# A change to a kernel

A Trainium2 kernel in raw Bass. Each change is traced through the code before it is run; then its result is given, and at the end why.

## The inputs

From the reference program:

~~~python
D_MODEL = 1024
BATCH = 1
SEQ = 256
DEPTH = 2
CHUNK = 64
Q_BLOCK = 128
HEAD_DIM = 64
D_MIX = D_MODEL
A_HEADS = 6
A_LEFT_CHUNKS = 8
A_REL_MAX = 128
A_NUM_REL = CHUNK + A_REL_MAX
B_HEADS = 5
IDX_HEADS = 8
IDX_DIM = 32
TOPK_MAX = 256
C_HEADS = 5
C_Q_RANK = 384
C_KV_RANK = 256
C_NOPE = 64
C_ROPE = 32
C_V = 64
D_FF = 2816
ROPE_THETA = 10000.0
EPS = 1e-6
NEG = -1e30
A_W = A_HEADS * HEAD_DIM
B_W = B_HEADS * HEAD_DIM
C_W = C_HEADS * C_V
IN_SIZES = (A_W, A_W, A_W, B_W, B_W, B_W, IDX_HEADS * IDX_DIM, IDX_DIM, IDX_HEADS,
            C_Q_RANK, C_KV_RANK, C_ROPE)
D_IN = 3 * A_W + 3 * B_W + IDX_HEADS * IDX_DIM + IDX_DIM + IDX_HEADS + C_Q_RANK + C_KV_RANK + C_ROPE
DEPTH_2 = 1
CTX_LEN = 256
GRID_W = 64
ML_WIDTH = D_MODEL // 2
ML_HEADS = 4
ML_HEAD_DIM = ML_WIDTH // ML_HEADS
ML_CHUNK = 128
GLA_WIDTH = D_MODEL - ML_WIDTH
GLA_HEADS = 4
GLA_DV = GLA_WIDTH // GLA_HEADS
GLA_KEY_WIDTH = GLA_WIDTH // 2
GLA_DK = GLA_KEY_WIDTH // GLA_HEADS
GLA_RANK = 16
def setup_inputs(seed=0):
    out = dict(first_inputs(seed))
    for name, value in second_inputs(seed + 1).items():
        if name != "x":
            out[name + "_2"] = value
    return out
def setup_inputs(seed=0):
    import zlib
    import numpy as np
    out = dict(_drawn_inputs(seed))
    spreads = {}
    factors = {'a_rel_bias': 3.405,
     'c_q_norm': 8.0,
     'c_kv_norm': 6.835,
     'ffn2_norm': 3.423,
     'b_mod_2': 2.813,
     'norm1_g_2': 7.836,
     'ml_norm_g_2': 64.0,
     'gla_alpha_b_2': 7.131,
     'gla_norm_g_2': 21.65,
     'norm2_g_2': 52.08,
     'norm_f_g_2': 8.463,
     'ml_conv_w_2': 6.406}
    for name, (base, spread) in spreads.items():
        noise = np.random.default_rng([zlib.crc32(name.encode()), seed]).standard_normal(out[name].shape)
        drawn = base * np.exp(spread * noise) if base else spread * noise
        out[name] = jnp.asarray(drawn.astype(out[name].dtype))
    for name, factor in factors.items():
        out[name] = (out[name] * factor).astype(out[name].dtype)
    return out
~~~

## The kernel

This version passes the check below. Parts that the changes do not touch are left out, as marked.

~~~python
import numpy as np
import concourse.bass as bass
from concourse import mybir
from contextlib import ExitStack
F32 = mybir.dt.float32
U32 = mybir.dt.uint32
F32R = mybir.dt.float32r
ALU = mybir.AluOpType
ACT = mybir.ActivationFunctionType
AX = mybir.AxisListType
NEG = -1e30
LOW = -3e38
EPS = 1e-6
class Signal:
    def __init__(self, sem):
        self.sem, self.n, self.k = sem, 0, 0
    def up(self):
        self.n += 1
        return self.sem, 1
    def last(self):
        return self.sem, self.n
    def next(self):
        self.k += 1
        return self.sem, self.k
# ... lines 25 to 27 left out
    def up(self):
        self.n += 16
        return self.sem, 16
    def next(self):
        self.k += 16
        return self.sem, self.k
# ... lines 34 to 39 left out
class Region:
    def __init__(self, base, at, end):
        self.base, self.at, self.end = base, at, end
    def __call__(self, *shape, parts=128):
        n = int(np.prod(shape))
        assert self.at + n <= self.end, (self.at, n, self.end)
        self.at += n
        return shaped(self.base[0:parts, self.at - n:self.at], shape)
class Tile:
    def __init__(self, n, src, shape, slot, split, stage, freed, after):
        self.n, self.src, self.shape, self.slot, self.split = n, src, shape, slot, split
        self.stage, self.freed, self.after = stage, freed, after
def build(nc, A, out):
    ctx = ExitStack()
    with ctx:
        def sb(name, *shape, dt=F32):
            return ctx.enter_context(nc.sbuf_tensor(name, list(shape), dt))
        def sig(name):
            return Signal(ctx.enter_context(nc.semaphore(name)))
# ... lines 59 to 61 left out
        PB = [BANK_PAIRS[i // 2][:, i % 2 * 512:(i % 2 + 1) * 512] for i in range(8)]
        NS, SLOT, BIGN = 5, 2240, 18468
        with (nc.sbuf_tensor("RAW", [128, NS * SLOT], F32) as RAW, nc.sbuf_tensor("HTF", [128, 8192], F32) as HTF,
              nc.sbuf_tensor("BIG", [128, BIGN], F32) as BIG, nc.sbuf_tensor("HIF", [128, NS * SLOT], F32) as HIF):
# ... lines 66 to 68 left out
        BIGR = sb("BIGR", 128, BIGN, dt=F32R)
        HIGH = sb("HIGH", 128, NS * SLOT, dt=F32R)
        HTH = HTR[:, 0:4096].rearrange("p (k t) -> p k t", k=8)
        HTL = HTR[:, 4096:8192].rearrange("p (k t) -> p k t", k=8)
        X = sb("X", 128, 2, 1024)
        CST = sb("CST", 128, 768)
        IDENT, J, J8 = CST[:, 0:128], CST[:, 128:256], CST[:, 256:384]
        ROPE = CST[:, 384:768].rearrange("p (b n) -> p b n", b=2)
        COLS = sb("COLS", 128, 256)
        MODC = sb("MODC", 128, 64)
        CT = sb("CT", 128, 16)
        SM = sb("SM", 128, 256)
# ... lines 81 to 85 left out
        v_step, s_step = sig("v_step"), sig("s_step")
# ... lines 87 to 90 left out
        MEM = [(RAW, HIGH, LOWS, i * SLOT, i * SLOT) for i in range(NS)] + \
# ... lines 92 to 94 left out
        gate_done, up_done, down_done = sig("gate_done"), sig("up_done"), sig("down_done")
# ... lines 96 to 100 left out
        def plan(src, shape, freed, after, split=True, stage=None, slots=NS):
# ... lines 102 to 107 left out
            raw, high, low, a, c = MEM[i]
# ... lines 109 to 114 left out
        def plan_ffn(i):
            l, which = i // 2, i % 2 + 1
            wg, wu, wd = (A[f"ffn{which}_w_{x}"][l] for x in ("gate", "up", "down"))
            wg = wg.rearrange("(k p) n -> p k n", p=128)
            wu = wu.rearrange("(k p) n -> p k n", p=128)
# ... lines 120 to 178 left out
        FAR_HIGH, FAR_LOW = [], []
        first_of = {i: FFN[i]["gate"][0].n for i in range(4)}
        hi = lo = 0
        for t in TILES:
            ffn_tile = any(t in g for f in FFN for g in (f["gate"], f["up"], f["down"], list(f["mod"].values())))
            ahead = 2 if ffn_tile or any(t is h["out"][3] for h in HYB) else 1
            def loaded(u):
                return all((w.before is None or w.before.after <= t.n) and
                           (w.stage is None or first_of[w.stage] <= t.n) for w in TILES[:u + 1])
            while hi < min(t.n + 2 + ahead, len(TILES)) and loaded(hi):
                hi += 1
            while lo < min(t.n + 1 + ahead, hi):
                lo += 1
            assert lo > t.n
            FAR_HIGH.append(hi)
# ... lines 194 to 207 stand in the diff
                    e.wait_ge(high_done.sem, u.splits)
                    e.tensor_tensor(u.l, u.raw, u.h.bitcast(F32), ALU.subtract).then_inc(*low_done.up())
        def tile_ready(e, t):
            e.wait_ge(low_done.sem, t.splits)
        def mm3(e, o, ls, rs):
            for k, ((lh, ll), (rh, rl)) in enumerate(zip(ls, rs)):
                e.matmul(o, lh, rh, start=k == 0, stop=False)
                e.matmul(o, lh, rl, start=False, stop=False)
                last = e.matmul(o, ll, rh, start=False, stop=k == len(ls) - 1)
            return last
        ROWS, ROWS2 = BIG[:, 7680:7808], BIG[:, 7808:7936]
# ... lines 219 to 222 left out
        nrow = 0
        for name, n in rows:
            COL[name] = nrow
            nrow += n
        def col(name, i):
            c = COL[name] + i
            return COLS[:, c:c + 1]
# ... lines 230 to 240 stand in the diff
                if nd == 1:
                    v = src.rearrange("(a p) -> a p", p=128)
                elif nd == 2:
                    v = src.rearrange("l (a p) -> (l a) p", p=128)
# ... lines 245 to 268 stand in the diff
        def condition_scalar(e):
            e.activation(COLS[:, 192:208], COLS[:, 176:192], ACT.Silu).then_inc(*fn_out.up())
        sq_done, ms_done, rs_done = sig("sq_done"), sig("ms_done"), sig("rs_done")
        hn_v, hn_s = sig("hn_v"), sig("hn_s")
        sqrt_tried = sig("sqrt_tried")
        turned, ht_high, ht_low, ht_shift = sig("turned"), sig("ht_high"), sig("ht_low"), sig("ht_shift")
        SQ, RSTD = SM[:, 64:68], SM[:, 68:70]
# ... lines 276 to 279 left out
        def sqrt_ready(e):
            e.wait_ge(*sqrt_tried.last())
            e.activation(SM[0:1, 70:71], ONES[0:1, 0:1], ACT.Sqrt).then_inc(*sqrt_tried.up())
        def squares_scalar(e, pieces, ready, x_before, hn):
            sqrt_ready(e)
            for b, lo, hi, n in pieces:
                e.wait_ge(ready.sem, x_before + n)
                e.activation(hn[:, b, lo:hi], X[:, b, lo:hi], ACT.Square, scale=1.0 / 32,
                             accum_out=SQ[:, 2 * b + (lo > 0):2 * b + (lo > 0) + 1]).then_inc(*sq_done.up())
        def sqrt_scalar(e, dst):
            e.wait_ge(*ms_done.next())
            e.activation(dst, dst, ACT.Sqrt).then_inc(*rs_done.up())
        counted = {"sq": 0}
        def rstd_vector(e, pieces):
            counted["sq"] += len(pieces)
            e.wait_ge(sq_done.sem, counted["sq"])
            parts = SQ.rearrange("p (b n) -> p n b", n=2)
            e.scalar_tensor_tensor(RSTD, parts[:, 0, :], EPS, parts[:, 1, :], ALU.add, ALU.add).then_inc(*v_step.up())
            e.wait_ge(*v_step.last())
            e.reciprocal(RSTD, RSTD).then_inc(*ms_done.up())
        def rstd_of(e, views, n, dst, junk):
# ... lines 301 to 305 left out
            e.tensor_scalar(dst, dst, 1.0 / n, EPS, ALU.mult, ALU.add).then_inc(*v_step.up())
            e.wait_ge(*v_step.last())
            e.reciprocal(dst, dst).then_inc(*ms_done.up())
        def normed_vector(e, pieces, hn):
            rstd_vector(e, pieces)
            e.wait_ge(*rs_done.next())
# ... lines 312 to 319 stand in the diff
                q = slice(j * 256, (j + 1) * 256)
                e.activation(hn[:, 0, q], X[:, 0, q], ACT.Copy, scale=RSTD[:, 0:1]).then_inc(*hn_s.up())
        def turn_tensor(e, src, banks, x_before=None):
            for kc in range(8):
                if x_before is None and kc % 2 == 0:
                    e.wait_ge(*hn_s.next())
                    e.wait_ge(*hn_v.next())
                elif x_before is not None and kc % 4 == 0:
                    e.wait_ge(x_done.sem, x_before + 3 + kc // 4)
# ... lines 329 to 339 left out
        def turn_scalar(e, gain, banks):
            turn_count["s"] += 1
            for kc in range(8):
                e.wait_ge(turned.sem, 8 * (turn_count["s"] - 1) + kc + 1)
                hd, _, ps = turned_views(kc, banks)
                e.activation(hd, ps, ACT.Copy, scale=1.0 if gain is None else gain(kc)).then_inc(*ht_high.up())
# ... lines 346 to 352 left out
        def turn_shifted_vector(e, gain, shift, banks):
            turn_count["v"] += 1
            for kc in range(9):
# ... lines 356 to 360 left out
                if kc > 0:
                    e.wait_ge(*ht_high.next())
                    hd, ld, _ = turned_views(kc - 1, banks)
# ... lines 364 to 371 left out
        def mm3_arriving(e, groups):
            turn_count["p"] += 1
            ends = []
            for k in range(8):
                e.wait_ge(ht_low.sem, 8 * (turn_count["p"] - 1) + k + 1)
                for o, ls, rs in groups:
                    (lh, ll), (rh, rl) = ls[k], rs[k]
                    e.matmul(o, lh, rh, start=k == 0, stop=False)
                    e.matmul(o, lh, rl, start=False, stop=False)
                    last = e.matmul(o, ll, rh, start=False, stop=k == 7)
                    if k == 7:
                        ends.append(last)
            return ends
        def turned_halves(s):
            return [(HTH[:, k, s], HTL[:, k, s]) for k in range(8)]
        def weight_halves(w, q):
            return [(w.h[:, k, q], w.l[:, k, q]) for k in range(8)]
        HT = [(HTH[:, k, 0:256], HTL[:, k, 0:256]) for k in range(8)]
# ... lines 390 to 394 left out
        F_HN, F_SG, F_PR, F_ACC = reg(2, 1024), reg(3, 256), reg(3, 256), reg(2, 256)
# ... lines 396 to 399 left out
        def ups(f):
            return PB[4 + f % 3 if f else 7][:, 256:512]
# ... lines 402 to 407 left out
        def ffn_tensor(e, i):
# ... lines 409 to 427 left out
            for f in range(22):
                bank = PB[4 + f % 3]
                q = slice((f % 2) * 128, (f % 2 + 1) * 128)
# ... lines 431 to 444 stand in the diff
                    mm3(e, bank[:, x * 256:(x + 1) * 256], weight_halves(w, q), HT).then_inc(*done.up())
                kc = f - 5
                if context and 0 <= kc < 8:
                    e.wait_ge(*(ctx_normed.next() if kc == 0 else ctx_shifted.at(kc)))
                    e.wait_ge(mod_stored.sem, mod_summed.n)
                    for b in range(2):
                        last = e.transpose(PB[7][:, 256 + b * 128:384 + b * 128], CX[:, b, kc * 128:(kc + 1) * 128],
                                           IDENT)
# ... lines 453 to 465 left out
        def ffn_vector(e, i, pieces):
            l, which = i // 2, i % 2 + 1
            base = 22 * i
# ... lines 469 to 474 stand in the diff
            def modulation(t, n, w):
# ... lines 476 to 483 left out
            for f in range(22):
# ... lines 485 to 489 left out
                e.tensor_tensor(F_PR[:, c, :], ups(f), F_SG[:, c, :], ALU.mult).then_inc(*prod_done.up())
# ... lines 491 to 495 left out
                e.tensor_tensor(F_AL[:, c, :], F_PR[:, c, :], F_AH[:, c, :].bitcast(F32),
                                ALU.subtract).then_inc(*halves_done.up())
# ... lines 498 to 519 left out
                if f >= 1 and mods_at(i, f - 1):
                    n, w = mods_at(i, f - 1)
                    e.wait_ge(*mod_summed.next())
                    e.tensor_tensor(MODC[:, 48 * w + 2 * n:48 * w + 2 * n + 2], PB[7][:, 2 * w:2 * w + 2],
                                    COLS[:, 128 + 2 * n:130 + 2 * n], ALU.add).then_inc(*mod_stored.up())
# ... lines 525 to 532 left out
            for b in range(2):
                for h in range(2):
                    e.wait_ge(*(down_done.at(base + 22) if b and h else group_done.next()))
                    xv = X[:, b, h * 512:(h + 1) * 512]
                    e.scalar_tensor_tensor(xv, PB[2 * b + h][:, :], 0.5, xv, ALU.mult, ALU.add).then_inc(*x_done.up())
        def ffn_scalar(e, i, pieces, ready, x_before):
            l, which = i // 2, i % 2 + 1
# ... lines 540 to 546 stand in the diff
            if i == 0:
                condition_scalar(e)
            for f in range(22):
# ... lines 550 to 553 left out
                e.wait_ge(up_done.sem, base + f + 1)
# ... lines 555 to 564 left out
        latent_normed, latent_turned, latent_split = sig("latent_normed"), sig("latent_turned"), sig("latent_split")
        index_roped, index_turned = sig("index_roped"), sig("index_turned")
# ... lines 567 to 573 left out
        att_summed, att_out = sig("att_summed"), sig("att_out")
        ot_turned, ot_high, ot_low = sig("ot_turned"), sig("ot_high"), sig("ot_low")
# ... lines 576 to 589 stand in the diff
        KCV = KC.rearrange("p b (h d) -> p b h d", d=96)
        tmp = Region(BIG, 6160, 6160 + 2048)
        RT, IK = (tmp(640), tmp(640)), tmp(2, 4, 32)
        RT_LATE = (H[:, 0, 2408:3048], H[:, 1, 2408:3048])
        WI = SM[:, 16:32].rearrange("p (b h) -> p b h", b=2)
        M8 = SM[:, 32:48].rearrange("p (b m) -> p b m", b=2)
        FREE = HTF[:, :].rearrange("p (i n) -> p i n", n=512)[:, :, 256:512]
        FREED = HTF[:, :].rearrange("p (i n) -> p i n", n=512)[:, :, 0:256]
        FREEDR = HTR[:, :].rearrange("p (i n) -> p i n", n=512)[:, :, 0:256]
        AQ, AK, CQ, CK = FREE[:, 0:3, :], FREE[:, 3:6, :], FREE[:, 6:11, :], FREE[:, 11:16, :]
        BQ, BK = FREED[:, 0:3, :], FREED[:, 3:6, :]
# ... lines 601 to 619 left out
        for dst, base, w, sc in ((AQ, 0, 384, 0.125), (AK, 384, 384, 1.0), (CQ, 0, 0, float(96 ** -0.5)), (CK, 0, 0, 1.0),
# ... lines 621 to 626 left out
            else:
                src = QC if dst is CQ else KC
                for h0, h1 in ((0, 2), (2, 4), (4, 5)):
                    HEADS.append((dst[0:96, h0:h1, :], [src[:, b, h * 96:(h + 1) * 96]
                                                        for h in range(h0, h1) for b in range(2)], sc))
        HEAD_BANKS = (5, 6, 5, 6, 2, 3, 2, 3, 2, 3, 0, 1, 2, 3)
# ... lines 633 to 646 stand in the diff
        PART = (slice(0, 128), slice(128, 384))
        def score_bank(i):
# ... lines 649 to 660 left out
        for i in range(NP + 1):
            if i + 1 < NP:
                ORDER.append(("score", i + 1))
            ready = pieces_[:3 if i < NP else 4] if i > 6 else []
# ... lines 665 to 674 left out
        def hybrid_tensor(e, l):
# ... lines 676 to 678 left out
            for what, *a in ORDER:
# ... lines 680 to 745 left out
                elif what == "heads":
# ... lines 747 to 754 left out
                    for g in range(*a):
# ... lines 756 to 758 left out
                        for x, src in enumerate(HEADS[g][1]):
                            m = src.shape[1]
                            last = e.transpose(PB[HEAD_BANKS[g]][0:m, x * 128:(x + 1) * 128], src, IDENT)
                        last.then_inc(*heads_turned.up())
                elif what == "score":
                    i = a[0]
# ... lines 765 to 773 stand in the diff
                        e.wait_ge(heads_read.sem, 14 * l + 14)
                        e.wait_ge(selected.sem, l + 1)
                    if i - 2 in TURN_AT:
                        e.wait_ge(ot_low.sem, 8 * l + TURN_AT[i - 2] + 1)
# ... lines 778 to 785 stand in the diff
                    e.wait_ge(att_exp.sem, base + i + 1)
                    if i == 0:
                        e.wait_ge(heads_read.sem, 14 * l + 4)
                    elif i == 1:
# ... lines 790 to 854 left out
        def project_out_vector(e, tiles, gate):
            for j in range(4):
                lows(e, tiles[j])
                for b in range(2):
                    bank = PB[(2 * j + b) % 4][:, 0:256]
# ... lines 860 to 991 left out
        def hybrid_scalar(e, l):
# ... lines 993 to 998 left out
            for what, *a in ORDER:
                if what == "prod":
# ... lines 1001 to 1010 left out
                    e.activation(H[:, b, j * 280:(j + 1) * 280], prod_bank(n), ACT.Copy,
                                 scale=RSTD[:, b:b + 1]).then_inc(*win_read.up())
# ... lines 1013 to 1023 left out
                elif what == "heads":
                    for g in range(*a):
# ... lines 1026 to 1029 left out
                        src = PB[HEAD_BANKS[g]][0:dst.shape[0], 0:dst.shape[1] * 256].rearrange("p (k n) -> p k n", n=256)
                        e.activation(dst, src, ACT.Copy, scale=sc).then_inc(*heads_read.up())
# ... lines 1032 to 1050 left out
                    if m % 2 == 0:
                        highs(e, t["out"][m // 2])
# ... lines 1053 to 1059 stand in the diff
                rope(e, H[:, b, 3048:3080].rearrange("p (n d) -> p n d", d=32), 1, 32, b, 128, RT).then_inc(*p_step.up())
            e.wait_ge(*p_step.last())
# ... lines 1062 to 1067 left out
            e.wait_ge(kv_done.sem, 4 * l + 4)
            for b in range(2):
# ... lines 1070 to 1075 stand in the diff
                x = rope(e, H[:, b, 1152:1792].rearrange("p (n d) -> p n d", d=64), 10, 64, b, 0, RT_LATE)
                x.then_inc(*(b_roped if b else p_step).up())
# ... lines 1078 to 1080 left out
        reg = Region(BIG, 0, BIGN)
        G1, G2 = reg(1024), reg(1024)
# ... lines 1083 to 1086 left out
        reg.at = AT_A + 3084
        QR, KR = Region(BIG, AT_A, AT_A + 1024)(4, 256), Region(BIG, AT_A + 1024, AT_A + 3072)(4, 512)
        QT, KT = reg(4, 256), reg(4, 512)
        AT_K = reg.at
        KTOK = reg(4, 512)
# ... lines 1092 to 1094 left out
        GT = SM[:, 0:64].rearrange("p (b g) -> p b g", b=4)
        spare = Region(RAW, 4 * SLOT, 5 * SLOT)
        BB, GP, GB, DG8 = spare(2, 2, 512), spare(4, 4, 8), spare(16), spare(4, 8, parts=8)
        spare = Region(HIF, 4 * SLOT, 5 * SLOT)
        LA, NAT, DEC = spare(2, 2, 512), spare(4, 5, 8), spare(32)
# ... lines 1100 to 1107 left out
        CS = [rr(4, 129), rr(4, 129)]
# ... lines 1109 to 1132 left out
        def use(name, dst, width, bank, engine=None, parts=128, scale=1.0, heads=False):
# ... lines 1134 to 1136 left out
            src = PB[bank][0:parts, 0:width]
# ... lines 1138 to 1198 left out
        def mixer_tensor(e):
            turn_tensor(e, M_HN, TURN_IN)
            tiles = iter(SECOND["in"])
            def features(name, w, c0, m, nt):
                bank = bank_for(e, name)
# ... lines 1204 to 1206 left out
            def tokens(name, w, c0, m, b):
                bank = bank_for(e, name)
# ... lines 1209 to 1747 left out
        CHUNKS = [[4, 5, 6, 7, 0, 1, 2, 3], [7, 6, 5, 4, 3, 2, 1, 0]]
# ... lines 1749 to 1753 left out
        squares, oo_done, gated = sig("squares"), sig("oo_done"), sig("hg_done")
# ... lines 1755 to 1892 left out
        def gla_scalar(e):
# ... lines 1894 to 1902 left out
            for s, c0 in enumerate((16, 40)):
                for k in range(8):
                    y = e.activation(DGS[s][:, k // 2, (k % 2) * 128:(k % 2 + 1) * 128], IDENT, ACT.Copy,
                                     scale=MODC[:, c0 + k:c0 + k + 1])
# ... lines 1907 to 1917 left out
        TURN_MIX = (4, 5, 4, 5, 4, 5, 6, 7)
# ... lines 1919 to 1926 left out
        def mix_turn_scalar(e, s):
            for kc in range(4 * s, 4 * s + 4):
                e.wait_ge(turned.sem, 8 * turn_count["s"] + kc + 1)
                hd, _, ps = turned_views(kc, TURN_MIX)
# ... lines 1931 to 1983 left out
        diagonal, row_mixed, row_added = sig("diagonal"), sig("row_mixed"), sig("row_added")
        sum_done, y_done = sig("sum_done"), sig("y_done")
        out_sem = arrival("out_sem")
        reg = Region(BIG, 2048, BIGN)
        P_HN, QP = reg(2, 1024), reg(2, 2, 256)
# ... lines 1989 to 2000 left out
        SQUARES = QP.rearrange("p a x n -> p (a x n)")
        ACC = HTF[:, 0:1024]
        MIXED = HTF[:, 1024:2048]
        FNG = HTF[:, 2048:3072]
# ... lines 2005 to 2024 left out
        GATHERS = [(0, 0, j) for j in range(32)]
# ... lines 2026 to 2028 left out
        def by_vector(p, j):
            return p == 7 and j % 2 == 0
        ROW_READ, MIXED_AT, FIRST_ROW = [], [], {}
        mixed = added = 0
        for g, (p, t, j) in enumerate(GATHERS):
            if j == 0:
                FIRST_ROW[p, t] = g
            if t == 0:
                ROW_READ.append(dot_done.at(32 * p + j + 1))
            elif by_vector(p, j):
                added += 1
                ROW_READ.append(row_added.at(added))
            else:
                mixed += 1
# ... lines 2043 to 2048 stand in the diff
            at, step = (8, 1) if p == 1 else (FIRST_ROW[p, 0] - 62, 4)
            PIECES += [("choice", p, n, at + step * n // 4) for n in range(0, 24, 4)]
            PIECES += [("norm", p - 1, 0, at + 7 * step), ("gates", p, 0, at + 8 * step)]
        PIECES.append(("norm", 7, 0, PIECES[-1][3] + 4))
        def peer_tensor(e):
# ... lines 2054 to 2103 left out
            e.wait_ge(score_read.sem, 8)
            for g, (p, t, j) in enumerate(GATHERS):
# ... lines 2106 to 2117 stand in the diff
            for j in range(8):
                lows(e, SECOND["wq"][j])
            e.wait_ge(*ht_low.last())
            for b in range(2):
                q = slice(b * 128, (b + 1) * 128)
# ... lines 2123 to 2191 left out
            def piece():
                kind, p, first, _ = PIECES[state["piece"]]
# ... lines 2194 to 2196 left out
                if kind == "gates":
                    e.wait_ge(*v_step.last())
                    e.tensor_tensor(gw, BS[:, b, h:h + 2, :], BS[:, b, h:h + 2, 0:1].broadcast_to([128, 2, 16]),
                                    ALU.subtract).then_inc(*fn_in.up())
                    return
                if kind == "norm":
                    e.wait_ge(*fn_out.next())
                    e.tensor_reduce(SM[:, 0:2], gw, AX.X, ALU.add).then_inc(*v_step.up())
                    e.wait_ge(*v_step.last())
                    e.reciprocal(SM[:, 8:10], SM[:, 0:2]).then_inc(*v_step.up())
# ... lines 2207 to 2224 left out
            def weights(p):
                b, q = p // 4, slice(32 * (p % 4), 32 * (p % 4) + 32)
                e.wait_ge(gelu_done.sem, p + 1)
                e.wait_ge(*v_step.last())
# ... lines 2229 to 2258 stand in the diff
                    e.wait_ge(keys_in.sem, 32)
                for n in range(23):
# ... lines 2261 to 2265 left out
            for g, (p, t, j) in enumerate(GATHERS):
# ... lines 2267 to 2274 left out
                if t == 0:
# ... lines 2276 to 2278 left out
                    e.tensor_tensor_reduce(out=JKS[:, j % 2, :], in0=row, in1=H2[b], scale=1.0, scalar=0.0, op0=ALU.mult,
                                           op1=ALU.add, accum_out=AV[:, b, c:c + 1]).then_inc(*dot_done.up())
                    if p and j == 0:
                        weights(p - 1)
                    if (p, j) == (1, 0):
                        e.wait_ge(query_done.sem, 8)
                        e.memset(ACC, 0.0).then_inc(*zeroed.up())
                elif by_vector(p, j):
                    e.wait_ge(*arrived)
                    e.wait_ge(*(row_added if j else zeroed).last())
                    e.scalar_tensor_tensor(ACC, row, AV[:, b, c:c + 1], ACC, ALU.mult, ALU.add).then_inc(*row_added.up())
# ... lines 2290 to 2296 left out
        def peer_scalar(e):
# ... lines 2298 to 2321 left out
            for g, (p, t, j) in enumerate(GATHERS):
# ... lines 2323 to 2326 left out
                if t == 1 and not by_vector(p, j):
                    n, c = MIXED_AT[g] - 1, 32 * (p % 4) + j
                    if j < 2:
                        e.wait_ge(weight_done.sem, p + 1)
                    if n > 3:
                        e.wait_ge(row_mixed.sem, n - 3)
# ... lines 2333 to 2342 stand in the diff
                    e.wait_ge(*fn_in.next())
                    e.activation(gw, gw, ACT.Exp).then_inc(*fn_out.up())
        def peer_gpsimd(e):
            tables = A["peer_u_2"][0], A["peer_v_2"][0]
            for g, (p, t, j) in enumerate(GATHERS):
# ... lines 2348 to 2352 left out
                if before_in_place(g) is not None:
                    e.wait_ge(*ROW_READ[before_in_place(g)])
                elif free:
                    e.wait_ge(query_done.sem, free)
                c = 32 * (p % 4) + j
                e.indirect_dma_start(out=place, out_offset=None, in_=tables[t],
# ... lines 2359 to 2365 stand in the diff
                while loaded < upto:
                    t = TILES[loaded]
                    loaded += 1
                    if t.before is not None:
                        e.wait_ge(*t.before.freed)
# ... lines 2371 to 2376 stand in the diff
                e.dma_start(WB, A["c_relw"][l]).then_inc(*bias_in.up())
                load(FFN[2 * l + 1]["up"][1].n)
            e.wait_ge(x_done.sem, X_AFTER["hyb1"])
            e.dma_start(CX, A["ctx_2"].rearrange("o (b p) n -> p (o b) n", p=128)).then_inc(*ctx_in.up())
            e.dma_start(FG, A["final_norm"].partition_broadcast(128)).then_inc(*gain_in.up())
            load(SECOND["in"][3].n)
            e.wait_ge(zeroed.sem, 1)
            e.dma_start(D64, A["c_cst2"][:, 1536:2048]).then_inc(*mixer_in.up())
            for d in range(2):
                e.dma_start(W2[d * 16:(d + 1) * 16, d * 256:(d + 1) * 256], A["gla_lr_w2_2"][0, d]).then_inc(*mixer_in.up())
            e.dma_start(GB, A["ml_gate_b_2"][0].partition_broadcast(128)).then_inc(*mixer_in.up())
            load(SECOND["in"][13].n)
            e.wait_ge(bank_full.sem, USE["GV13"] + 1)
            for x in (MASK, GM):
                i = 0 if x is MASK else 256
                e.dma_start(x, A["c_cst2"][:, i:i + 256].rearrange("p (d t) -> p d t", d=2)).then_inc(*mixer_in.up())
            load(SECOND["wq"][1].n)
            e.wait_ge(out_done.sem, 2)
            e.dma_start(KEYS, A["peer_keys_2"][0].rearrange("h s k q -> k (h s) q")).then_inc(*keys_in.up())
            load(SECOND["wq"][4].n)
            e.wait_ge(copy_s.sem, 6)
            e.dma_start(IO16, A["c_cst2"][:, 2048:2064]).then_inc(*keys_in.up())
            load(len(TILES))
# ... lines 2400 to 2409 stand in the diff
            hybrid_tensor(e, 0)
# ... lines 2411 to 2492 left out
def tensors(nc, inputs):
    arrays, A = {}, {}
# ... lines 2495 to 2501 left out
    for name, a in arrays.items():
        A[name[3:]] = nc.dram_tensor(name, a.shape, mybir.dt.from_np(a.dtype), kind="ExternalInput").ap()
# ... lines 2504 to 2507 left out
def kernel(**inputs):
# ... lines 2509 to 2511 left out
    arrays, A = tensors(nc, inputs)
# ... lines 2513 to 2516 left out
~~~

## The check

Each version is built for the chip and then run in the instruction-level simulator with its race detector on. The run must end, and the outputs must be finite and agree with the reference within bounds. A version can fail by a data race, a semaphore race, a deadlock, NaN or inf, wrong values, a read of memory that it has not written, or a refusal by the build. The simulator fills memory that was never written with NaN and refuses most reads of bytes that still belong to an earlier tile. The race detector takes semaphore waits and drains, with what follows from them, as order. Queue order serves between TensorE's matmuls and transposes, except in the row-tile case below; on another engine it does not order a compute instruction's write after an earlier compute instruction's read, whatever the distance. It also counts as data races, when nothing orders them, two engines on one PSUM bank and 32-partition quadrant, reads included; two matmuls from different row tiles of one tiling mode into one bank and quadrant; and two Pool instructions in which different Q7 cores both read or both write the same 16 partitions, the cores being counted from each operand's start partition. A wait on an engine's compute instruction covers its earlier compute instructions. Most reads of SBUF or PSUM bytes last written under another tensor's name are refused, padding included.

## Change 1, to the kernel above

~~~diff
--- before.py
+++ after.py
@@ -194,14 +194,18 @@
             FAR_LOW.append(lo)
         made = {"high": 0, "low": 0}
         def highs(e, t):
-            while made["high"] < FAR_HIGH[t.n]:
+            highs_upto(e, FAR_HIGH[t.n])
+        def highs_upto(e, n):
+            while made["high"] < n:
                 u = TILES[made["high"]]
                 made["high"] += 1
                 if u.split:
                     e.wait_ge(slot_in[u.slot].sem, 16 * u.visit)
                     e.activation(u.h, u.raw, ACT.Copy).then_inc(*high_done.up())
         def lows(e, t):
-            while made["low"] < FAR_LOW[t.n]:
+            lows_upto(e, FAR_LOW[t.n])
+        def lows_upto(e, n):
+            while made["low"] < n:
                 u = TILES[made["low"]]
                 made["low"] += 1
                 if u.split:
@@ -230,11 +234,6 @@
         cst_in, x_in = arrival("cst_in"), arrival("x_in")
         rows_turned, cols_done, ones_done = sig("rows_turned"), sig("cols_done"), sig("ones_done")
         def setup_scalar(e):
-            e.wait_ge(*ones_done.next())
-        fn_in, fn_out = sig("fn_in"), sig("fn_out")
-        def setup_sync(e):
-            e.dma_start(X[:, :, :], A["x"].rearrange("o (b p) n -> p (o b) n", p=128)).then_inc(*x_in.up())
-            e.dma_start(CST[:, 0:768], A["c_cst"]).then_inc(*cst_in.up())
             for name, n in rows:
                 src = A[name]
                 nd = len(src.shape)
@@ -245,24 +244,31 @@
                 else:
                     v = src.rearrange("l k (a p) -> (l k a) p", p=128)
                 e.dma_start(ROWS[COL[name]:COL[name] + n, :], v).then_inc(*cst_in.up())
+            e.wait_ge(*ones_done.next())
+        fn_in, fn_out = sig("fn_in"), sig("fn_out")
+        def setup_sync(e, load):
+            e.dma_start(X[:, :, :], A["x"].rearrange("o (b p) n -> p (o b) n", p=128)).then_inc(*x_in.up())
+            e.dma_start(CST[:, 0:768], A["c_cst"]).then_inc(*cst_in.up())
             e.dma_start(ROWS2[0:48, :], A["b_mod_2"].rearrange("l (a p) -> (l a) p", p=128)).then_inc(*cst_in.up())
             e.dma_start(ROWS2[48:56, :], A["c_2"].rearrange("l (a p) -> (l a) p", p=128)).then_inc(*cst_in.up())
             e.dma_start(ROWS2[56:64, :], A["c_ctx_2"].rearrange("(a p) -> a p", p=128)).then_inc(*cst_in.up())
             e.dma_start(FREE[96:98, 6:16, :], A["c_mask"]).then_inc(*cst_in.up())
+            load(2)
         N_CST = 16 * (1 + len(rows) + 4)
         def setup_tensor(e):
             e.wait_ge(cst_in.sem, N_CST)
-            e.transpose(PB[0][:, 0:nrow], ROWS[0:nrow, :], IDENT[0:nrow, 0:nrow])
-            e.transpose(PB[1][:, 0:64], ROWS2[0:64, :], IDENT[0:64, 0:64]).then_inc(*rows_turned.up())
+            e.transpose(PB[4][:, 0:nrow], ROWS[0:nrow, :], IDENT[0:nrow, 0:nrow])
+            e.transpose(PB[7][:, 0:64], ROWS2[0:64, :], IDENT[0:64, 0:64]).then_inc(*rows_turned.up())
         def setup_vector(e):
             e.memset(ONES[:, :], 1.0).then_inc(*ones_done.up())
             e.memset(NROW[:, :], NEG)
             e.memset(HALF[:, :], 0.0).then_inc(*v_step.up())
             e.wait_ge(*v_step.last())
             e.memset(HALF[:, 0:64], 1.0)
+        def columns_vector(e):
             e.wait_ge(*rows_turned.next())
-            e.tensor_copy(COLS[:, 0:nrow], PB[0][:, 0:nrow])
-            e.tensor_copy(COLS[:, 128:192], PB[1][:, 0:64]).then_inc(*cols_done.up())
+            e.tensor_copy(COLS[:, 0:nrow], PB[4][:, 0:nrow])
+            e.tensor_copy(COLS[:, 128:192], PB[7][:, 0:64]).then_inc(*cols_done.up())
         def condition_vector(e):
             e.wait_ge(*fn_out.next())
             e.tensor_copy(CT[:, :], COLS[:, 192:208]).then_inc(*v_step.up())
@@ -312,8 +318,9 @@
             for j in range(4):
                 q = slice(j * 256, (j + 1) * 256)
                 e.tensor_scalar(hn[:, 1, q], X[:, 1, q], RSTD[:, 1:2], None, ALU.mult).then_inc(*hn_v.up())
-        def normed_scalar(e, pieces, ready, x_before, hn):
+        def normed_scalar(e, pieces, ready, x_before, hn, halves=0):
             squares_scalar(e, pieces, ready, x_before, hn)
+            highs_upto(e, halves)
             sqrt_scalar(e, RSTD)
             e.wait_ge(*rs_done.last())
             for j in range(4):
@@ -431,14 +438,22 @@
                 if f >= 3:
                     e.wait_ge(prod_done.sem, base + f - 2)
                 wg, wu = (FFN[i][kind][f // 2] for kind in ("gate", "up"))
-                if f == 0:
+                if f == 0 and i == 0:
+                    tile_ready(e, wg)
+                    mm3_arriving(e, [(bank[:, 0:256], weight_halves(wg, q), HT)])[0].then_inc(*gate_done.up())
+                    second = slice(128, 256)
+                    mm3(e, PB[5][:, 0:256], weight_halves(wg, second), HT).then_inc(*gate_done.up())
+                    tile_ready(e, wu)
+                    mm3(e, ups(0), weight_halves(wu, q), HT).then_inc(*up_done.up())
+                    mm3(e, PB[5][:, 256:512], weight_halves(wu, second), HT).then_inc(*up_done.up())
+                elif f == 0:
                     tile_ready(e, wg)
                     tile_ready(e, wu)
                     ends = mm3_arriving(e, [(o, weight_halves(w, q), HT) for o, w in ((bank[:, 0:256], wg), (ups(0), wu))])
                     ends[0].then_inc(*gate_done.up())
                     ends[1].then_inc(*up_done.up())
                 for x, (w, done) in enumerate(((wg, gate_done), (wu, up_done))):
-                    if f == 0:
+                    if f == 0 or (i, f) == (0, 1):
                         continue
                     if f % 2 == 0:
                         tile_ready(e, w)
@@ -469,6 +484,9 @@
             context = i == 3
             name = f"ffn{which}_norm"
             normed_vector(e, pieces, F_HN)
+            if i == 0:
+                columns_vector(e)
+                lows_upto(e, 1)
             turn_vector(e, lambda kc: col(name, l * 8 + kc), TURN_FFN)
             if i == 0:
                 condition_vector(e)
@@ -540,7 +558,7 @@
             base = 22 * i
             context = i == 3
             name = f"ffn{which}_norm"
-            normed_scalar(e, pieces, ready, x_before, F_HN)
+            normed_scalar(e, pieces, ready, x_before, F_HN, 0 if i else 1)
             if i == 0:
                 e.wait_ge(*cols_done.next())
             turn_scalar(e, lambda kc: col(name, l * 8 + kc), TURN_FFN)
@@ -576,14 +594,22 @@
         bias_in, bias_masked = arrival("bias_in"), sig("bias_masked")
         c = Region(BIG, 0, BIGN)
         H, O, WB = c(2, 3080), c(2, 1024), c(6, 256)
+        WB_AT = c.at - 6 * 256
         H_HN = O
         LTH, LTL = Region(BIGR, c.at, BIGN)(5, 256), Region(BIGR, c.at + 1280, BIGN)(5, 256)
         lt = Region(BIG, c.at, c.at + 2560)
-        SCR, WRK, SEL, TMP = lt(2, 256), lt(2, 256), lt(2, 256), lt(2, 256)
+        SCR, WRK, SEL, TMP = (lt(2, 256) for _ in range(4))
+        SEL = Region(BIGR, c.at + 1024, c.at + 1536)(2, 256)
         c.at += 2560
+        LN_AT = c.at
         LN = c(2, 640)
         QC, KV, KC = c(2, 480), c(2, 640), c(2, 480)
         INDEX = c(768)
+        BIAS_LOW = Region(BIGR, WB_AT, BIGN)(6, 256)
+        spare = Region(BIGR, c.at, BIGN)
+        BIAS_HIGH = [spare(3, 256), Region(BIGR, LN_AT + 768, BIGN)(2, 256), Region(BIGR, 2112, 2368)(1, 256)]
+        J_R, IDENT_R = spare(128), Region(BIGR, 3080 + 2112, 3080 + 2368)(128)
+        HIGH_OF = [BIAS_HIGH[0][:, h, :] for h in range(3)] + [BIAS_HIGH[1][:, h, :] for h in range(2)] + [BIAS_HIGH[2][:, 0, :]]
         IQT, IKT = INDEX[:, 0:512].rearrange("p (k n) -> p k n", k=2), INDEX[:, 512:768]
         QCV = QC.rearrange("p b (h d) -> p b h d", d=96)
         KVV = KV.rearrange("p b (h d) -> p b h d", d=128)
@@ -633,14 +659,15 @@
         PAIRS = []
         for h in range(6):
             r = slice(64 * (h % 2), 64 * (h % 2) + 64)
-            PAIRS.append((AQ[r, h // 2, :], AK[r, h // 2, :], [(J, WB[:, h, 128 * (1 - b):256]) for b in range(2)],
+            PAIRS.append((AQ[r, h // 2, :], AK[r, h // 2, :], [[(J_R, x[:, 128 * (1 - b):256]) for x in (HIGH_OF[h], BIAS_LOW[:, h, :])]
+                                                               for b in range(2)],
                           [H[:, b, 768 + h * 64:768 + (h + 1) * 64] for b in range(2)], O[:, :, h * 64:(h + 1) * 64], False))
         for h in (1, 2, 3, 4, 0):
             PAIRS.append((CQ[0:98, h, :], CK[0:98, h, :], None, [KVV[:, b, h, 64:128] for b in range(2)],
                           O[:, :, 704 + h * 64:704 + (h + 1) * 64], False))
         for h in (4, 0, 1, 2, 3):
             r = slice(64 * (h % 2), 64 * (h % 2) + 64)
-            PAIRS.append((BQ[r, h // 2, :], BK[r, h // 2, :], [(IDENT, SEL[:, b, 0:128 * (b + 1)]) for b in range(2)],
+            PAIRS.append((BQ[r, h // 2, :], BK[r, h // 2, :], [[(IDENT_R, SEL[:, b, 0:128 * (b + 1)])] for b in range(2)],
                           [H[:, b, 1792 + h * 64:1792 + (h + 1) * 64] for b in range(2)],
                           O[:, :, 384 + h * 64:384 + (h + 1) * 64], True))
         NP = len(PAIRS)
@@ -765,9 +792,11 @@
                     q, k, added, vs, dst, late = PAIRS[i]
                     if i == 0:
                         e.wait_ge(heads_read.sem, 14 * l + 4)
-                        e.wait_ge(*bias_masked.next())
+                        e.wait_ge(bias_masked.sem, 5 * l + 3)
                     if i == 1:
                         e.wait_ge(scored.sem, 2 * l + 2)
+                    if i == 3:
+                        e.wait_ge(bias_masked.sem, 5 * l + 5)
                     if i == 6:
                         e.wait_ge(heads_read.sem, 14 * l + 10)
                     if late:
@@ -778,8 +807,8 @@
                     for b in range(2):
                         o = score_bank(i)[:, PART[b]]
                         last = e.matmul(o, q[:, b * 128:(b + 1) * 128], k[:, 0:128 * (b + 1)], start=True, stop=added is None)
-                        if added is not None:
-                            last = e.matmul(o, *added[b], start=False, stop=True)
+                        for x in added[b] if added is not None else ():
+                            last = e.matmul(o, *x, start=False, stop=x is added[b][-1])
                     last.then_inc(*att_scored.up())
                 elif what == "probs":
                     i = a[0]
@@ -1053,7 +1082,23 @@
         def hybrid_gpsimd(e, l):
             e.wait_ge(bias_in.sem, 16 * (l + 1))
             e.memset(WB[64:128, :, 192:256], NEG).then_inc(*bias_masked.up())
-            e.wait_ge(*bias_masked.last())
+            def bias_halves(views, heads, matrix, src):
+                e.wait_ge(*bias_masked.last())
+                e.tensor_copy(matrix, src)
+                h = heads.start
+                for v in views:
+                    n = v.shape[1]
+                    x = e.tensor_copy(v, WB[:, h:h + n, :])
+                    h += n
+                x.then_inc(*bias_masked.up())
+                e.wait_ge(*bias_masked.last())
+                h = heads.start
+                for v in views:
+                    n = v.shape[1]
+                    x = e.tensor_tensor(BIAS_LOW[:, h:h + n, :], WB[:, h:h + n, :], v.bitcast(F32), ALU.subtract)
+                    h += n
+                x.then_inc(*bias_masked.up())
+            bias_halves(BIAS_HIGH[0:1], range(0, 3), J_R, J)
             e.wait_ge(win_read.sem, 22 * l + 8)
             for b in range(2):
                 rope(e, H[:, b, 2112:2400].rearrange("p (n d) -> p n d", d=32), 9, 32, b, 128, RT).then_inc(*p_step.up())
@@ -1070,6 +1115,9 @@
                 e.tensor_copy(KCV[:, b, :, 0:64], KVV[:, b, :, 0:64])
                 x = e.tensor_copy(KCV[:, b, :, 64:96], H[:, b, 3048:3080].unsqueeze(1).broadcast_to([128, 5, 32]))
             x.then_inc(*kc_done.up())
+            e.wait_ge(index_turned.sem, 2 * l + 2)
+            e.wait_ge(latent_split.sem, l + 1)
+            bias_halves(BIAS_HIGH[1:3], range(3, 6), IDENT_R, IDENT)
             e.wait_ge(win_read.sem, 22 * l + 22)
             e.wait_ge(*p_step.last())
             for b in range(2):
@@ -2043,6 +2091,7 @@
                 ROW_READ.append(row_mixed.at(mixed))
             MIXED_AT.append(mixed)
         END = [max(g for g, (p, t, j) in enumerate(GATHERS) if t == 1 and p == 4 * b + 3) for b in range(2)]
+        LAST_MIX = max(g for g, (p, t, j) in enumerate(GATHERS) if t == 1 and not by_vector(p, j))
         SUM_AT = [END[0] + 3, END[1]]
         PIECES = [("gates", 0, 0, 0)]
         for p in range(1, 8):
@@ -2106,12 +2155,14 @@
                 if t == 0 or by_vector(p, j):
                     continue
                 n, b = MIXED_AT[g] - 1, p // 4
+                last = g == LAST_MIX
                 e.wait_ge(*diagonal.next())
                 e.wait_ge(row_in[place_of(g)].sem, 16 * visit(g))
                 for h in range(2):
                     x = e.matmul(PB[4 * b + h][:, :], DIAG[:, n % 4, :], PLACES[place_of(g)][0][:, h * 512:(h + 1) * 512],
-                                 start=(p, j) == (4 * b, 0), stop=g == END[b])
-                x.then_inc(*row_mixed.up())
+                                 start=(p, j) == (4 * b, 0), stop=g == END[0] or last)
+                    if h or last:
+                        x.then_inc(*row_mixed.up())
         def peer_vector(e):
             normed_vector(e, PIECES_OUT, P_HN)
             turn_shifted_vector(e, lambda kc: GA[:, 4, kc:kc + 1], lambda kc: GA[:, 5, kc:kc + 1], TURN_QUERY)
@@ -2229,30 +2280,33 @@
                 e.tensor_tensor(AV[:, b, q], AV[:, b, q],
                                 GW[:, b, 2 * (p % 4):2 * (p % 4) + 2, :].rearrange("p h k -> p (h k)"),
                                 ALU.mult).then_inc(*weight_done.up())
+            def gated(b, h, src, sem):
+                q = slice(h * 512, (h + 1) * 512)
+                e.tensor_tensor(MIXED[:, q], src, G2[:, q], ALU.mult).then_inc(*v_step.up())
+                e.wait_ge(*v_step.last())
+                e.tensor_tensor(X[:, b, q], X[:, b, q], MIXED[:, q], ALU.add).then_inc(*sem.up())
             def block_sum(b):
-                e.wait_ge(row_mixed.sem, MIXED_AT[END[b]])
                 if b:
                     e.wait_ge(*row_added.last())
+                    for h in range(2):
+                        gated(b, h, ACC[:, h * 512:(h + 1) * 512], v_step)
                 for h in range(2):
-                    q = slice(h * 512, (h + 1) * 512)
-                    if b:
-                        e.tensor_tensor(ACC[:, q], ACC[:, q], PB[4 + h][:, :], ALU.add).then_inc(*v_step.up())
-                        e.wait_ge(*v_step.last())
-                    x = e.tensor_tensor(MIXED[:, q], ACC[:, q] if b else PB[h][:, :], G2[:, q], ALU.mult)
-                x.then_inc(*v_step.up())
-                e.wait_ge(*v_step.last())
-                e.tensor_tensor(X[:, b, :], X[:, b, :], MIXED, ALU.add).then_inc(*sum_done.up())
+                    e.wait_ge(row_mixed.sem, MIXED_AT[END[b]] + (b and h))
+                    e.wait_ge(*v_step.last())
+                    gated(b, h, PB[4 * b + h][:, :], sum_done)
             def block_out(b):
-                d = SM[:, 16 + b:17 + b]
-                counted["sq"] += 1
+                d = SM[:, 16 + 2 * b:17 + 2 * b]
+                counted["sq"] += 2
                 e.wait_ge(sq_done.sem, counted["sq"])
-                e.tensor_scalar(d, d, EPS, None, ALU.add).then_inc(*v_step.up())
+                e.scalar_tensor_tensor(d, d, EPS, SM[:, 17 + 2 * b:18 + 2 * b], ALU.add, ALU.add).then_inc(*v_step.up())
                 e.wait_ge(*v_step.last())
                 e.reciprocal(d, d).then_inc(*ms_done.up())
                 e.wait_ge(*rs_done.next())
                 e.wait_ge(gain_in.sem, 32)
                 e.wait_ge(*sum_done.last())
-                e.scalar_tensor_tensor(X[:, b, :], X[:, b, :], d, FNG, ALU.mult, ALU.mult).then_inc(*y_done.up())
+                for h in range(2):
+                    q = slice(h * 512, (h + 1) * 512)
+                    e.scalar_tensor_tensor(X[:, b, q], X[:, b, q], d, FNG[:, q], ALU.mult, ALU.mult).then_inc(*y_done.up())
             for h in range(2):
                 e.wait_ge(score_read.sem, h + 1)
                 if h == 0:
@@ -2333,10 +2387,13 @@
                     e.activation(DIAG[:, n % 4, :], IDENT, ACT.Copy, scale=AV[:, b, c:c + 1]).then_inc(*diagonal.up())
                 for b in range(2):
                     if g == SUM_AT[b]:
-                        d = SM[:, 16 + b:17 + b]
-                        e.wait_ge(*sum_done.next())
-                        e.activation(SQUARES, X[:, b, :], ACT.Square, scale=1.0 / 32, accum_out=d).then_inc(*sq_done.up())
-                        sqrt_scalar(e, d)
+                        sqrt_ready(e)
+                        for h in range(2):
+                            q = slice(h * 512, (h + 1) * 512)
+                            e.wait_ge(*sum_done.next())
+                            e.activation(SQUARES[:, q], X[:, b, q], ACT.Square, scale=1.0 / 32,
+                                         accum_out=SM[:, 16 + 2 * b + h:17 + 2 * b + h]).then_inc(*sq_done.up())
+                        sqrt_scalar(e, SM[:, 16 + 2 * b:17 + 2 * b])
                 while softs and softs[0][1] <= g:
                     p_ = softs.pop(0)[0]
                     gw = GW[:, p_ // 4, 2 * (p_ % 4):2 * (p_ % 4) + 2, :]
@@ -2359,7 +2416,6 @@
                                      in_offset=bass.IndirectOffsetOnAxis(ap=IDX[:, p // 4, c:c + 1], axis=0)
                                      ).then_inc(*row_in[place_of(g)].up())
         def sync(e):
-            setup_sync(e)
             loaded = 0
             def load(upto):
                 nonlocal loaded
@@ -2371,6 +2427,7 @@
                     if t.stage:
                         e.wait_ge(x_done.sem, X_AFTER[f"ffn{t.stage}"] - 4)
                     e.dma_start(t.raw, t.src).then_inc(*slot_in[t.slot].up())
+            setup_sync(e, load)
             for l in range(2):
                 load(HYB[l]["in"][4].n)
                 e.wait_ge(x_done.sem, X_AFTER[f"hyb{l}"] - 4)
@@ -2400,10 +2457,11 @@
             e.wait_ge(query_done.sem, 8)
             e.wait_ge(zeroed.sem, 3)
             e.dma_start(FNG, A["norm_f_g_2"].partition_broadcast(128)).then_inc(*gain_in.up())
-            for b in range(2):
-                e.wait_ge(y_done.sem, b + 1)
-                e.dma_start(out[0, b * 128:(b + 1) * 128, :], X[:, b, :]).then_inc(*out_sem.up())
-            e.wait_ge(out_sem.sem, 32)
+            for i in range(4):
+                b, q = i // 2, slice(i % 2 * 512, (i % 2 + 1) * 512)
+                e.wait_ge(y_done.sem, i + 1)
+                e.dma_start(out[0, b * 128:(b + 1) * 128, q], X[:, b, q]).then_inc(*out_sem.up())
+            e.wait_ge(out_sem.sem, 64)
         def tensor(e):
             setup_tensor(e)
             ffn_tensor(e, 0)
~~~

### Trace

1. Hunks in order.
- `highs_upto` and `lows_upto` are split out of `highs` and `lows`; the counters `made` are shared.
- `setup_scalar` now issues the ROWS DMAs, `setup_sync` ends in `load(2)`, and the row transposes move from PB[0]/PB[1] to PB[4]/PB[7]. `columns_vector` now runs after `normed_vector`.
- The first FFN handles f=0 and f=1 together, using PB[4], PB[5] and PB[7].
- Hybrid: SEL, the bias halves, J_R and IDENT_R move to BIGR. `bias_masked` counts 5 per layer.
- Peer: `row_mixed` gets one extra increment, sums and squares go by halves (SM 16:20), `y_done` reaches 4 and `out_sem` 64.

2. Setup DMAs. `N_CST = 16 * (1 + len(rows) + 4)` counts CST, the rows, three ROWS2 loads and the mask. The same DMAs still exist, only from two queues. The only printed wait is for the full total, so mixing queues leaves no partial value to be met. The issue in `setup_scalar` needs no earlier wait.

3. ROWS against F_HN. The vector hn writes can now precede `rows_turned`. Could F_HN overlap BIG 7680:7936? In the earlier code the scalar's Square already writes all of `hn` with no wait on `cst_in`; an overlap would have raced there. So the two are disjoint.

4. PB[4] and PB[7] against the turn. `columns_vector` may read them while `turn_tensor` writes the TURN_FFN banks (list left out). For every i > 0, `mm3_arriving` writes `bank[:, 0:256]` of PB[4] and `ups(0)` of PB[7] while turned banks are still being read, so likely a passing TURN_FFN cannot hold 4 or 7. The first matmul into PB[4] waits `ht_low` >= 1, a vector increment behind the column copies, and a wait covers earlier instructions. PB[7] follows. The question likely closes.

5. COLS. Scalar waits `cols_done.next()` before `turn_scalar`. The vector's low halves are computed from scalar's `ht_high`, which already follows that wait.

6. First tile. `load(2)` gives tiles 0 and 1. Scalar's `highs_upto(e, 1)` waits `slot_in`; vector's `lows_upto(e, 1)` waits `high_done`. `made` then stands at 1, so later calls continue at tile 1. Tensor takes `tile_ready(wg)`, the arriving group, and later `tile_ready(wu)`, met by vector's ordinary lows after the turn, as before. No cycle shows.

7. f=0 and f=1. For f=1, `bank` is PB[5], q is 128:256 and `ups(1)` is PB[5][:, 256:512]: the same targets as the new lines. `gate_done` goes 1, 2 and `up_done` 1, 2; the f=1 trip skips. Could PB[5] still be a turned bank being read? `mm3_arriving` has waited for all 8 `ht_low`, so those reads are over. Scalar waits `up_done` base+f+1, so f=0 reads of PB[4] and PB[7] meet tensor only in PB[5], and f=1 reads wait for 2. Each group starts after the former in its bank is complete, so clearing bits is harmless.

8. Hybrid addresses. H 0:6160, O to 8208, WB 8208:9744, c.at = 9744. SEL was the third 512 block at 10768, and 9744+1024 = 10768. LN 12304:13584, QC to 14544, KV to 15824, KC to 16784, INDEX to 17552. `spare(3, 256)` ends at 18320 and J_R at 18448, below 18468. BIAS_HIGH[1] is 13072:13584, the tail of LN; BIAS_HIGH[2] is H[:,0,2112:2368]; IDENT_R is H[:,1,2112:2240], all index query columns.

9. Names. J_R, the high halves and IDENT_R are written as BIGR by Pool before tensor reads them as BIGR. BIAS_LOW lies exactly on WB: the subtract reads WB heads 0:3 and writes the same elements, and the second call reads heads 3:6, still last written as BIG. SEL's printed reader is the matmul; its writers are left out, and they write through the new name.

10. Reuse of live bytes. The second `bias_halves` waits `index_turned` 2l+2 and `latent_split` l+1. Index queries are consumed by the index transposes and LN by the latent transposes. The increment lines are left out; the constants read as both blocks turned and one split per layer. The spare tail is written after `bias_in`, whose DMA waits `x_done` of the finished FFN.

11. Counts. Memset 1, copies 2, subtract 3, then 4 and 5. Score 0 waits 5l+3 and score 3 waits 5l+5; layer 1 gives 8 and 10. Heads 3 to 5 and the late pairs come after score 3. Pool's second part needs `kv_done` 4l+4; its place in ORDER is left out, but score 1 already waits `scored`, behind the index turn. The Pool memset on partitions 64:128 is followed by a wait, so differing cores are ordered.

12. Values. High plus low keeps the bias close to fp32, and NEG in one rounded word remains about -1e30. J and the identity are exact. Both operands of each such matmul are F32R. A Pool write of F32R is met here; the Trainium skill does not say it is barred.

13. Peer matmul tail. By_vector takes even j of p=7, so LAST_MIX is j=31, equal to END[1]. Its h=0 increment brings `row_mixed` to MIXED_AT, h=1 to one more. Earlier rows keep their counts. `block_sum(0)` waits MIXED_AT[END[0]] + 0; `block_sum(1)` adds 1 for h=1. Vector reads PB[4] while tensor may write PB[5], separate banks.

14. `gated` dependencies. MIXED to X has a `v_step` wait. In block 1 the ACC additions signal `v_step`, and `e.wait_ge(*v_step.last())` precedes the PSUM pass, ordering both the X reread and the MIXED rewrite. ACC follows `row_added.last()`. Block 0's MIXED reads lie before later waited vector instructions.

15. Squares and output. `sum_done` takes 1, 2 and then 3, 4, matched by four `next()`. `sq_done` rises by 2 per block with `counted` += 2. Columns 16/17 and 18/19 are summed with EPS before reciprocal and Sqrt, the form of `rstd_vector`. `sqrt_ready` waits its own last write. SM 18 and 19 may have other peer users in left-out lines; the printed ones use 0:2 and 8:10. `y_done` gives 4, and four DMAs give 64.

16. Weighing. No fault follows from the printed lines. The riskiest new access is Pool writing bias halves over LN and the index queries; `e.wait_ge(index_turned.sem, 2 * l + 2)` and `e.wait_ge(latent_split.sem, l + 1)` close it. Remaining risk lies in left-out users of SEL and in ORDER. The forecast is a pass.

Verdict before the run: it passes the check (chance of passing: 77 in 100).

### Result

The version passed the check. It also gave the right result on a Trainium2 chip.

## Why change 1 passed

A near version failed with a data race:

~~~text
PsumBankConflict: PSUM bank conflict (core 0): DVE READ(PB0) and the earlier PE WRITE(PB0) both use PSUM bank 0, partitions 0-31, and nothing orders them: the earlier instruction is PE instruction #4 and engine DVE is only synchronized with PE instructions through #2.
Prior Instruction I-552 :  PE Matmult out=[dt.float32@PB0_set+128:[[1024, 128], [1, 128]]] in=[dt.float32@CST_set:[[768, 128], [1, 128]], dt.float32@BIG_set+1024:[[18468, 128], [1, 128]]] start_tensor_calc=True stop_tensor_calc=True is_transpose=True tile_size=(128, 128) tile_position=(0, 0)  update:S[turned]++1
[cut]
~~~

From that version to this one:

~~~diff
--- before.py
+++ after.py
@@ -258,6 +258,6 @@
         def setup_tensor(e):
             e.wait_ge(cst_in.sem, N_CST)
-            e.transpose(PB[0][:, 0:nrow], ROWS[0:nrow, :], IDENT[0:nrow, 0:nrow])
-            e.transpose(PB[1][:, 0:64], ROWS2[0:64, :], IDENT[0:64, 0:64]).then_inc(*rows_turned.up())
+            e.transpose(PB[4][:, 0:nrow], ROWS[0:nrow, :], IDENT[0:nrow, 0:nrow])
+            e.transpose(PB[7][:, 0:64], ROWS2[0:64, :], IDENT[0:64, 0:64]).then_inc(*rows_turned.up())
         def setup_vector(e):
             e.memset(ONES[:, :], 1.0).then_inc(*ones_done.up())
@@ -268,6 +268,6 @@
         def columns_vector(e):
             e.wait_ge(*rows_turned.next())
-            e.tensor_copy(COLS[:, 0:nrow], PB[0][:, 0:nrow])
-            e.tensor_copy(COLS[:, 128:192], PB[1][:, 0:64]).then_inc(*cols_done.up())
+            e.tensor_copy(COLS[:, 0:nrow], PB[4][:, 0:nrow])
+            e.tensor_copy(COLS[:, 128:192], PB[7][:, 0:64]).then_inc(*cols_done.up())
         def condition_vector(e):
             e.wait_ge(*fn_out.next())
~~~

The easiest break was moving the column copies. In the starting kernel `setup_vector` read PB[0] and PB[1] before `normed_vector` raised `hn_v`. `turn_tensor` waits on `hn_v`, so the old order protected those reads. `columns_vector` now runs after `hn_v` is raised, so TensorE can already be turning `hn` while VectorE copies the rows.

In the near version the row transposes were PE #1 and #2, and `rows_turned` covered PE only through #2. PE #4, an `hn` transpose from `BIG_set+1024` into `PB0_set+128` that raises `turned`, met a DVE read of PB0. The DVE read is likely `e.tensor_copy(COLS[:, 0:nrow], PB[0][:, 0:nrow])`.

Here `PB[4][:, 0:nrow]` and `PB[7][:, 0:64]` keep the rows away from the turning banks. `mm3_arriving` writes PB[4] and PB[7] in the later FFNs while later chunks are still being read, so neither can be a TURN_FFN bank of a later chunk. The first matmul into PB[4] waits for `ht_low`, which VectorE raises after both copies, and PB[7] is written later still.

The deciding rule, in the message, the check and the Trainium skill's PSUM page, is that two engines on one bank and quadrant need an order. The skill measured such overlaps as errors on trn2; the near version on a chip is not run.

The trace in hindsight. The forecast was right. Step 4 decided it: "likely a passing TURN_FFN cannot hold 4 or 7", plus the `ht_low` wait. It did not name the loss of the old `hn_v` order, which is what made the bank choice matter. The recount agrees: `spare` ends at 18448 of 18468, `bias_masked` reaches 5 and then 10, `out_sem` 64. Step 10 rested on left-out increments of `index_turned` and `latent_split`, step 11 on the left-out ORDER, step 13 on the partly left-out GATHERS, and step 15 left other users of SM 18 and 19 open. The pass settles these for the simulator, and the chip run gave the right result.

To carry over. When a PSUM read is moved past the signal that lets TensorE continue, list the banks TensorE writes next and check that the read's bank is not among them until a later wait covers the read.
